# A change to a kernel

A Trainium2 kernel in raw Bass. Each change is traced through the code before it is run; then its result is given, and at the end why.

## The inputs

From the reference program:

~~~python
D_MODEL = 1024
BATCH = 1
SEQ = 512
DEPTH = 2
MLA_HEADS = 6
MLA_Q_RANK = 384
MLA_KV_RANK = 256
MLA_NOPE = 64
MLA_ROPE = 32
MLA_QK = MLA_NOPE + MLA_ROPE
MLA_V = 64
DIFF_HEADS = 4
DIFF_QK = 64
DIFF_V = 2 * DIFF_QK
GQA_HEADS = 6
GQA_KV_HEADS = 2
GQA_GROUP = GQA_HEADS // GQA_KV_HEADS
GQA_DIM = 64
GRID_W = 64
Q_BLOCK = 128
ROPE_THETA = 10000.0
EPS = 1e-6
FFN_HIDDEN = -(-(8 * D_MODEL) // (3 * 256)) * 256
IN_SIZES = [
    MLA_Q_RANK, MLA_KV_RANK, MLA_ROPE,
    DIFF_HEADS * 2 * DIFF_QK, DIFF_HEADS * 2 * DIFF_QK, DIFF_HEADS * DIFF_V,
    GQA_HEADS * GQA_DIM, GQA_KV_HEADS * GQA_DIM, GQA_KV_HEADS * GQA_DIM,
]
IN_WIDTH = sum(IN_SIZES)
IN_OFFSETS = [int(v) for v in np.cumsum(IN_SIZES)[:-1]]
MIX_WIDTH = MLA_HEADS * MLA_V + DIFF_HEADS * DIFF_V + GQA_HEADS * GQA_DIM
DEPTH_2 = 1
CTX_LEN = 256
CHUNK = 64
GLA_HEADS = 4
GLA_DK = D_MODEL // 2
GLA_DV = D_MODEL
GLA_DK_HEAD = GLA_DK // GLA_HEADS
GLA_DV_HEAD = GLA_DV // GLA_HEADS
GLA_RANK = 16
def setup_inputs(seed=0):
    out = dict(first_inputs(seed))
    for name, value in second_inputs(seed + 1).items():
        if name != "x":
            out[name + "_2"] = value
    return out
def setup_inputs(seed=0):
    import zlib
    import numpy as np
    out = dict(_drawn_inputs(seed))
    spreads = {}
    factors = {'mla_q_norm': 8.0,
     'mla_kv_norm': 5.486,
     'mla_q_gain': 8.0,
     'mla_k_gain': 8.0,
     'gqa_q_gain': 8.0,
     'gqa_k_gain': 8.0,
     'mlstm_conv_w_2': 7.554,
     'mlstm_conv_b_2': 8.0,
     'mlstm_norm_g_2': 3.428}
    for name, (base, spread) in spreads.items():
        noise = np.random.default_rng([zlib.crc32(name.encode()), seed]).standard_normal(out[name].shape)
        drawn = base * np.exp(spread * noise) if base else spread * noise
        out[name] = jnp.asarray(drawn.astype(out[name].dtype))
    for name, factor in factors.items():
        out[name] = (out[name] * factor).astype(out[name].dtype)
    return out
~~~

## The kernel

This version passes the check below. Parts that the changes do not touch are left out, as marked.

~~~python
import numpy as np
from contextlib import ExitStack
import concourse.bass as bass
from concourse import mybir
F32 = mybir.dt.float32
ALU = mybir.AluOpType
ACT = mybir.ActivationFunctionType
AX = mybir.AxisListType
D, S, L, P = 1024, 512, 2, 128
KT, TT = D // P, S // P
EPS = 1e-6
AH, AR, AC, AN, AQK, AV = 6, 384, 256, 64, 96, 64
# ... lines 13 to 17 left out
FF = 2816
FT = FF // P
CT = 256 // P
NH2, DK, DV = 4, 128, 256
CH = 64
# ... lines 23 to 30 left out
class Program:
    def __init__(self, engine, chain=None):
        self.e, self.chain, self.seen = engine, chain, {}
    def more(self, sem, k=1):
        self.seen[sem] = self.seen.get(sem, 0) + k
        self.e.wait_ge(sem, self.seen[sem])
    def do(self, ins, sem=None):
        sem = sem or self.chain
        ins.then_inc(sem, 1)
        self.more(sem)
    def also(self, sem):
        self.e.sem_inc(sem, 1)
class Banks:
    def __init__(self, banks, filled, emptied):
        self.banks, self.filled, self.emptied, self.n = banks, filled, emptied, 0
    def fill(self, engine):
        if self.n >= len(self.banks):
            engine.wait_ge(self.emptied, self.n - len(self.banks) + 1)
        self.n += 1
        return self.banks[(self.n - 1) % len(self.banks)]
    def take(self, engine):
        self.n += 1
        engine.wait_ge(self.filled, self.n)
        return self.banks[(self.n - 1) % len(self.banks)]
def build(nc, A, out):
    ctx = ExitStack()
    with ctx:
        def sb(name, shape, dt=F32):
            return ctx.enter_context(nc.sbuf_tensor(name, shape, dt))
# ... lines 60 to 70 stand in the diff
        eps = sb("eps", [P, 1])
        ropeA = C[:, 0:256].rearrange("p (a b c) -> p a b c", a=4, b=2)
        ropeB = C[:, 256:768].rearrange("p (a b c) -> p a b c", a=4, b=2)
        ropeG = C[:, 768:1280].rearrange("p (a b c) -> p a b c", a=4, b=2)
# ... lines 75 to 78 left out
        fg = sb("fg", [P, L, 2 * KT + 5])
# ... lines 80 to 82 left out
        cvec = sb("cvec", [P, KT, 2])
        bada = sb("bada", [P, 48])
# ... lines 85 to 89 left out
        mod = sb("mod", [P, 48, 2])
        gm = sb("gm", [P, 3, KT])
# ... lines 92 to 103 left out
        nmax = sb("nmax", [P, 4])
        rsum = sb("rsum", [P, 4])
        rinv = sb("rinv", [P, 4])
        ss = sb("ss", [P, TT, 16])
        rs = sb("rs", [P, TT, 16])
# ... lines 109 to 114 stand in the diff
        vtmp = R[:, 10752:11904].rearrange("p (a c) -> p a c", a=2)
# ... lines 116 to 124 stand in the diff
        mixT = QK[:, 0:10, :]
        A_SLOTS = list(range(8)) + list(range(16, 20))
        VA, VB, VG = 0, AH * AV, AH * AV + BH * BV
        Y = R[:, 0:4096].rearrange("p (a c) -> p a c", a=KT)
# ... lines 129 to 187 left out
        ctxin = R[:, 14208:16256].rearrange("p (t c) -> p t c", t=CT)
# ... lines 189 to 194 left out
        w_in = [sem(f"w_in{i}") for i in range(NSLOT)]
        read_by = []
        a_full, a_free = sem("a_full"), sem("a_free")
        d_full, d_free = sem("d_full"), sem("d_free")
        s_full, s_max, s_exp = sem("s_full"), sem("s_max"), sem("s_exp")
        act_step, dve_step, pool_step = sem("act_step"), sem("dve_step"), sem("pool_step")
        setup = sem("setup")
        sq_ready = sem("sq_ready")
        root_ready = sem("root_ready")
        xn_ready = sem("xn_ready")
        x_ready = sem("x_ready")
        c_ready = sem("c_ready")
        csq_ready = sem("csq_ready")
        hsq_ready, hsq_used = sem("hsq_ready"), sem("hsq_used")
        ss_ready, rt_ready = sem("ss_ready"), sem("rt_ready")
# ... lines 210 to 215 stand in the diff
        out_done = sem("out_done")
        vec_in, tab_in, ctx_in, wup_zero = sem("vec_in"), sem("tab_in"), sem("ctx_in"), sem("wup_zero")
        cs_ready, mod_ready = sem("cs_ready"), sem("mod_ready")
        ctx_ready = sem("ctx_ready")
        z_ready, min_ready, ln_ready, b_ready, b2_ready = sem("z_ready"), sem("min_ready"), sem("ln_ready"), sem("b_ready"), sem("b2_ready")
# ... lines 221 to 230 left out
        def slot(i, k, c, off=0):
            return ring[:, i, off:off + k * c].rearrange("p (k c) -> p k c", k=k)
        def cols(w, a, b):
            return w.rearrange("(k p) c -> p k c", p=P)[:, :, a:b]
# ... lines 235 to 242 stand in the diff
            yield lambda i: [(slot(i, KT, b), cols(w, c1, c1 + b))]
            yield lambda i: [(slot(i, KT, b), cols(w, c1 + b, c1 + 2 * b))]
            yield lambda i: [(slot(i, KT, 512), cols(w, 0, 512))]
            yield lambda i: [(slot(i, KT, c1 - 512), cols(w, 512, c1))]
            yield lambda i: [(slot(i, KT, b), cols(w, c1 + 2 * b, c1 + 3 * b))]
# ... lines 248 to 265 stand in the diff
        def second_pieces():
            w = A["w_in_2"][0]
            yield lambda i: [(slot(i, KT, 32), cols(w, O_LR, O_LR + 32))]
            for o in (O_GLA, O_ML):
                if o is O_ML:
                    yield lambda i: [(slot(i, KT, 16), cols(w, O_GATES, O_GATES + 16))]
                for h in range(NH2):
                    yield lambda i, h=h, o=o: [
                        (slot(i, KT, DK, 0), cols(w, o[0] + h * DK, o[0] + (h + 1) * DK)),
                        (slot(i, KT, DK, KT * DK), cols(w, o[1] + h * DK, o[1] + (h + 1) * DK)),
                        (slot(i, KT, DV, 2 * KT * DK), cols(w, o[2] + h * DV, o[2] + (h + 1) * DV))]
                    yield lambda i, h=h, o=o: [(slot(i, KT, DV), cols(w, o[3] + h * DV, o[3] + (h + 1) * DV))]
            for m in range(KT):
                yield lambda i, m=m: [
                    (slot(i, KT, P, n * KT * P), cols(src, a + m * P, a + (m + 1) * P))
# ... lines 281 to 292 stand in the diff
            u = ap.unsqueeze(at)
            return u.broadcast_to([*u.shape[:at], n, *u.shape[at + 1:]])
        def norm_rope_A(pg, e, l, t, tmp):
            for j in range(2):
                Tq = T[:, t, j * 576:(j + 1) * 576].rearrange("p (h d) -> p h d", h=AH)
                pg.do(e.tensor_tensor(Tq, Tq, bc(rsA[:, t, j * 6:(j + 1) * 6], AQK, 2), ALU.mult))
                pg.do(e.tensor_tensor(Tq, Tq, bc(gA[:, l, j, :], AH, 1), ALU.mult))
# ... lines 300 to 317 left out
        def finish_act(act, ap, ab, f):
            ysb = R[:, 14208:14208 + TT * D].rearrange("p (t c) -> p t c", t=TT)
            for t in range(TT):
                for half in range(2):
                    bank = ab.take(act)
                    ap.do(f(ysb[:, t, half * 512:(half + 1) * 512], bank[:, :], ACT.Copy), a_free)
            act.dma_start(out[0].rearrange("(t p) c -> p t c", p=P), ysb).then_inc(out_done, 16)
        block = ctx.enter_context(nc.Block())
        @block.gpsimd
        def _(pool):
            pg = Program(pool, pool_step)
            n = 0
            def small(dst, src):
                nonlocal n
# ... lines 332 to 338 stand in the diff
            small(linit[:, :, :], A["c_linit"])
            for l in range(L):
                for j, (q, dim, dst) in enumerate([("mla_q_gain", AQK, gA), ("diff_q_gain", BD, gB), ("gqa_q_gain", GD, gG)]):
                    small(dst[:, l, 0, :], rows(A[q][l], dim))
                    small(dst[:, l, 1, :], rows(A[q.replace("_q_", "_k_")][l], dim))
                small(gO[:, l, :], rows(A["diff_out_gain"][l], BV))
                for j, nm in enumerate(["diff_lq1", "diff_lk1", "diff_lq2", "diff_lk2"]):
                    small(lq[:, l, j, :], rows(A[nm][l], BD))
                at = 0
                for nm, k in [("attn_norm", KT), ("ffn_norm", KT), ("mla_q_norm", 3), ("mla_kv_norm", 2)]:
# ... lines 349 to 352 left out
            def vector(dst, src):
                nonlocal n2
                pool.dma_start(dst, src, allow_slow_non_contiguous=True).then_inc(vec_in, 16)
# ... lines 356 to 361 left out
            for j, nm in enumerate(["norm1_g_2", "norm2_g_2", "final_g_2", "gla_norm_g_2", "mlstm_norm_g_2"]):
                vector(vec2[:, j, :], by_feature(A[nm] if nm == "final_g_2" else A[nm][0]))
            for j in range(3):
                vector(convw[:, j, :], by_feature(A["mlstm_conv_w_2"][0, j]))
            vector(convb[:, :], by_feature(A["mlstm_conv_b_2"][0]))
            for d in range(2):
                vector(bdec[:, d, :], by_feature(A["gla_b_dec_2"][0, d]))
            vector(bgate[:, :], A["mlstm_b_gate_2"][0].rearrange("g h -> h g"))
            assert n2 == N_VEC, n2
            for l in range(L):
                pg.more(inv_ready)
                for t in range(TT):
                    norm_rope_A(pg, nc.gpsimd, l, t, ptmp)
            pg.more(x_ready, KT * 2 * L)
            pool.dma_start(ctxin, A["ctx_2"][0].rearrange("(t p) c -> p t c", p=P)).then_inc(ctx_in, 16)
            pool.dma_start(tribias, A["c_tribias"]).then_inc(tab_in, 16)
            pool.dma_start(tri, A["c_tri"]).then_inc(tab_in, 16)
            pool.dma_start(pick, A["c_pick"]).then_inc(tab_in, 16)
            pg.do(nc.gpsimd.memset(wup, 0.0))
            for d in range(2):
                pool.dma_start(wup[d * RANK:(d + 1) * RANK, d, :], A["gla_w_up_2"][0, d]).then_inc(tab_in, 16)
        @block.tensor
        def _(pe):
            pp = Program(pe)
            ab, db = Banks(A_BANKS, a_full, a_free), Banks(D_BANKS, d_full, d_free)
            piece = 0
            got = [0] * NSLOT
            def weights(dmas=1):
                nonlocal piece
                i = piece % NSLOT
                got[i] += 16 * dmas
                pe.wait_ge(w_in[i], got[i])
                piece += 1
                return i
            def mm(o, a, b, first, last):
                return nc.tensor.matmul(o, a, b, start=first, stop=last)
            def group(ring_, o, pairs):
                for k, (a, b) in enumerate(pairs):
                    ins = mm(o, a, b, k == 0, k == len(pairs) - 1)
                return ins
            def transposes(views, rows_):
                bank = ab.fill(pe)
                for t, v in enumerate(views):
                    ins = nc.tensor.transpose(bank[0:rows_, t * P:(t + 1) * P], v, ident[:, :])
                ins.then_inc(a_full, 1)
# ... lines 407 to 410 left out
            def square_sum(k0, k1, src, ready):
                bank = ab.fill(pe)
                for k in range(k0, k1):
                    pp.more(ready)
                    ins = mm(bank[:, :], ones[:, :], src(k), k == k0, k == k1 - 1)
                ins.then_inc(a_full, 1)
            unit = 0
            def tokens(ring_, act, K, w, c, n):
                for t in range(TT):
                    bank = ring_.fill(pe)
                    group(ring_, bank[:, 0:n], [(act(k)[:, t * P:(t + 1) * P], w[:, k, c:c + n]) for k in range(K)]) \
                        .then_inc(ring_.filled, 1)
            def attend(units):
# ... lines 424 to 426 left out
                def scores(j):
                    q, k, _ = units[j]
                    mm(S_BANKS[(u0 + j) % 2][:, :], q, k, True, True).then_inc(s_full, 1)
# ... lines 430 to 433 left out
                for j in range(N):
# ... lines 435 to 443 left out
                    group(db, bank[:, 0:n], [(PTb[:, u % 2, s * P:(s + 1) * P], V[:, s, vs[0]:vs[1]]) for s in range(TT)]) \
                        .then_inc(d_full, 1)
                unit += N
            X = lambda k: xn[:, k, :]
            def layer(l):
# ... lines 449 to 455 left out
                for m in range(4):
                    bank = ab.fill(pe)
                    group(ab, bank[:, :], [(slot(i, KT, 512)[:, k, m * P:(m + 1) * P], X(k)) for k in range(KT)]).then_inc(a_full, 1)
                read_by.append((a_full, ab.n))
                i = weights()
                w = slot(i, KT, c1 - 512)
                bank = ab.fill(pe)
                group(ab, bank[:, :], [(w[:, k, 0:P], X(k)) for k in range(KT)]).then_inc(a_full, 1)
                tokens(ab, X, KT, w, P, RD)
                read_by.append((a_full, ab.n))
                square_sum(0, 3, lambda k: QK[:, k, :], csq_ready)
                square_sum(3, 5, lambda k: QK[:, k, :], csq_ready)
                for n in (512, GH * GD, 2 * GK * GD):
# ... lines 469 to 474 stand in the diff
                pp.more(c_ready, 5)
                i = weights()
                for half in range(2):
                    tokens(ab, lambda k: cT[:, k, :], 3, slot(i, 3, 576), half * 288, 288)
                read_by.append((a_full, ab.n))
                i = weights()
                for half in range(2):
                    tokens(ab, lambda k: cT[:, 3 + k, :], 2, slot(i, 2, 768), half * 384, 384)
                read_by.append((a_full, ab.n))
# ... lines 484 to 498 left out
                pe.wait_ge(d_free, db.n)
                for f in (0, 1, 2, 7, 8, 9):
                    transposes([O[:, t, f * P:(f + 1) * P] for t in range(TT)], P)
                pp.more(o_ready, TT)
# ... lines 503 to 505 left out
                for a, e in WO:
                    i = weights()
                    w = slot(i, 10, e - a)
                    for m in range((e - a) // P):
                        bank = db.fill(pe)
                        group(db, bank[:, :], [(w[:, k, m * P:(m + 1) * P], mixT[:, k, :]) for k in range(10)]).then_inc(d_full, 1)
# ... lines 512 to 544 stand in the diff
            def job(ring_, o, pairs):
                bank = ring_.fill(pe)
                group(ring_, o(bank), pairs).then_inc(ring_.filled, 1)
            pe.wait_ge(ctx_in, 16)
            for kp in range(4):
                bank = ab.fill(pe)
                for k in range(2):
                    for t in range(CT):
                        ins = nc.tensor.transpose(bank[:, k * 256 + t * P:k * 256 + (t + 1) * P],
                                                  ctxin[:, t, (2 * kp + k) * P:(2 * kp + k + 1) * P], ident[:, :])
                ins.then_inc(a_full, 1)
            bank = ab.fill(pe)
            for k in range(KT):
                pp.more(sq_ready)
                ins = mm(bank[:, 0:256], ones[:, :], Xc(k), k == 0, k == KT - 1)
            ins.then_inc(a_full, 1)
            square_sum(0, KT, X, sq_ready)
            pp.more(xn_ready, 2 * KT)
            i = weights()
            w = slot(i, KT, 32)
            job(ab, lambda b: b[0:32, 0:256], [(w[:, k, :], Xc(k)) for k in range(KT)])
            job(ab, lambda b: b[0:32, :], [(w[:, k, :], X(k)) for k in range(KT)])
            read_by.append((a_full, ab.n))
            pe.wait_ge(tab_in, 80)
            def project(mlstm, part):
                if part == 0:
                    i = weights(3)
                    wq, wk, wv = (slot(i, KT, DK, 0), slot(i, KT, DK, KT * DK), slot(i, KT, DV, 2 * KT * DK))
                    job(ab, lambda b: b[:, :], [(wq[:, k, :], X(k)) for k in range(KT)])
# ... lines 574 to 590 left out
            def key_transposes(src):
                for a, n in ((0, 4), (4, 2)):
                    bank = ab.fill(pe)
                    for t in range(n):
                        ins = nc.tensor.transpose(bank[:, t * P:(t + 1) * P], src[:, (a + t) * P:(a + t + 1) * P], ident[:, :])
                    ins.then_inc(a_full, 1)
            def gla_scan(h, d):
# ... lines 598 to 600 left out
                for j in range(TT):
                    ins = mm(bank[:, j * P:(j + 1) * P], ki[:, d, j * P:(j + 1) * P], qd[:, d, j * P:(j + 1) * P], True, True)
                ins.then_inc(d_full, 1)
                key_transposes(kd[:, d, :])
                pe.wait_ge(a_free, ab.n)
                for c in gla_order(d)[:-1]:
                    b_, t = c % 2 * CH, c // 2
# ... lines 608 to 610 left out
                for j in range(TT):
                    bank = db.fill(pe)
                    mm(bank[:, 0:DV], SC[:, d, j, :], v_[:, CT + j, 0:DV], True, False)
                    for half in range(2):
                        s_ = gla_order(d).index(4 + 2 * j + half)
                        ins = mm(bank[half * CH:(half + 1) * CH, 0:DV], qd[:, d, j * P + half * CH:j * P + (half + 1) * CH],
                                 ST[:, s_, 0:DV], False, True)
                    ins.then_inc(d_full, 1)
            def head_outputs():
                pp.more(og_normed)
                for m in range(2):
                    bank = db.fill(pe)
                    for t in range(TT):
                        ins = nc.tensor.transpose(bank[:, t * P:(t + 1) * P], og[:, t, m * P:(m + 1) * P], ident[:, :])
                    ins.then_inc(d_full, 1)
# ... lines 626 to 652 left out
            for d in range(2):
                for j in range(TT):
                    o = (d * TT + j) * NH2
                    ins = nc.tensor.transpose(bank[:, o:o + NH2], rM[d][:, 256 + j * P:256 + (j + 1) * P], ident[0:NH2, 0:NH2])
            ins.then_inc(d_full, 1)
            def mlstm_scan(h, d):
                q_, k_, v_, _ = head(h)
                if d == 0:
                    pp.more(mqk_ready)
                    bank = ab.fill(pe)
                    for j in range(TT):
                        ins = mm(bank[:, j * P:(j + 1) * P], k_[:, 256 + j * P:256 + (j + 1) * P], q_[:, j * P:(j + 1) * P], True, True)
                    ins.then_inc(a_full, 1)
# ... lines 666 to 669 left out
                mm(bank[:, 256:262], sel, mrow[:, d, 3, :], True, True).then_inc(d_full, 1)
                job(db, lambda b: b[:, :], [(sel, rWI[d][:, :])])
                bank = db.fill(pe)
                for j in range(TT):
                    mm(bank[:, j * P:(j + 1) * P], sel, rE[d][:, j * P:(j + 1) * P], True, False)
                    ins = mm(bank[:, j * P:(j + 1) * P], rA[d][:, j * P:(j + 1) * P], sel, False, True)
                ins.then_inc(d_full, 1)
# ... lines 677 to 713 left out
            for t in range(TT):
                for half in range(2):
                    bank = ab.fill(pe)
                    for f in range(4):
                        ins = nc.tensor.transpose(bank[:, f * P:(f + 1) * P], xn[:, half * 4 + f, t * P:(t + 1) * P], ident[:, :])
                    ins.then_inc(a_full, 1)
        @block.sync
        def _(sp):
            sp.dma_start(xin, A["x"][0].rearrange("(t p) c -> p t c", p=P)).then_inc(x_in, 16)
            sp.dma_start(ident[:, :], A["c_ident"][:, :]).then_inc(x_in, 16)
            n = 0
            def load(piece):
                nonlocal n
                i = n % NSLOT
                if n >= NSLOT:
                    sp.wait_ge(*read_by[n - NSLOT])
# ... lines 730 to 740 stand in the diff
            ap = Program(act, act_step)
            ab = Banks(A_BANKS, a_full, a_free)
            f = nc.scalar.activation
            for k in range(KT):
                bank = ab.take(act)
                ap.do(f(xT[:, k, :], bank[:, :], ACT.Copy), a_free)
                ap.also(x_ready)
            act.wait_ge(setup, 2)
            act.wait_ge(lam_dot, L)
            ap.do(f(lams[:, :, 2:4], lams[:, :, 0:2], ACT.Exp), lam_exp)
            act.wait_ge(vec_in, 16 * N_VEC)
# ... lines 752 to 757 stand in the diff
                    ap.do(f(xn[:, k, :], xT[:, k, :], ACT.Square), sq_ready)
                bank = ab.take(act)
                ap.do(f(PTb[:, 0, :], bank[:, :], ACT.Sqrt, bias=eps[:, :], scale=1.0 / D), a_free)
                ap.also(root_ready)
            def head_squares(src, n):
# ... lines 763 to 765 left out
                ap.do(f(SQ[:, sqn % 2, 0:n], src, ACT.Square), hsq_ready)
                sqn += 1
            def copy_out(dst, src, sem=None):
                ap.do(f(dst, src, ACT.Copy), sem)
# ... lines 770 to 783 left out
            def layer(l):
# ... lines 785 to 803 left out
                for t in range(TT):
                    bank = ab.take(act)
                    copy_out(V[:, t, VB:VB + 512], bank[:, :], a_free)
                for t in range(TT):
                    bank = ab.take(act)
                    copy_out(Tg[:, t, 0:384], bank[:, 0:384], a_free)
                    head_squares(Tg[:, t, 0:384], 384)
                for t in range(TT):
                    bank = ab.take(act)
                    copy_out(Tg[:, t, 384:512], bank[:, 0:128])
                    copy_out(V[:, t, VG:VG + 128], bank[:, 128:256], a_free)
# ... lines 815 to 820 stand in the diff
                for half in range(2):
                    for t in range(TT):
                        bank = ab.take(act)
                        copy_out(T[:, t, half * 288:(half + 1) * 288], bank[:, 0:288], a_free)
# ... lines 825 to 841 left out
                for h in range(12):
                    bank = ab.take(act)
                    copy_out(QK[0:96, A_SLOTS[h], :], bank[0:96, :], a_free)
# ... lines 845 to 847 left out
                for h in (0, 1, 2, 7, 8, 9, 3, 4, 5, 6):
                    bank = ab.take(act)
                    copy_out(mixT[:, h, :], bank[:, :], a_free)
# ... lines 851 to 862 stand in the diff
                bank = ab.take(act)
                ap.do(f(ctxT[:, 2 * kp:2 * kp + 2, :], bank[:, :].rearrange("p (k c) -> p k c", k=2), ACT.Copy), a_free)
            ap.also(ctx_ready)
            for k in range(KT):
                ap.do(f(U0[:, k, :], ctxT[:, k, :], ACT.Square), sq_ready)
            bank = ab.take(act)
            ap.do(f(PTb[:, 1, 0:256], bank[:, 0:256], ACT.Sqrt, bias=eps[:, :], scale=1.0 / D), a_free)
            ap.also(root_ready)
            norm_root(1, False)
            for a, n in ((0, 256), (256, 512)):
                bank = ab.take(act)
                copy_out(lrT[:, a:a + n], bank[0:32, 0:n], a_free)
            def evacuate_gla(h, part):
                q_, k_, v_, g_ = head(h)
                if part == 0:
# ... lines 878 to 880 left out
                    ap.do(f(q_, bank[:, :], ACT.Copy, scale=float(DK) ** -0.5), a_free)
                    for a, n in ((0, 256), (256, 512)):
                        bank = ab.take(act)
                        copy_out(k_[:, a:a + n], bank[:, 0:n], a_free)
# ... lines 885 to 892 left out
            def decay_exponents(h, d):
# ... lines 894 to 904 left out
                last = W3.rearrange("p (c l) -> p c l", l=CH)[:, :, CH - 1 if d == 0 else 0]
# ... lines 906 to 941 left out
            def evacuate_mlstm(h):
# ... lines 943 to 950 left out
                copy_out(raw[:, 773:1285], bank[:, :], a_free)
                ap.also(raw_ready)
                for t in range(6):
                    bank = ab.take(act)
                    copy_out(v_[:, t, 0:DV], bank[:, 0:DV], a_free)
                for m in range(2):
                    bank = ab.take(act)
                    ap.do(f(g_[:, m, :], bank[:, :], ACT.Sigmoid), a_free)
# ... lines 959 to 965 stand in the diff
                ap.do(f(rWK[d], rWK[d], ACT.Exp))
                ap.do(f(rWI[d], rWI[d], ACT.Exp))
                ap.do(f(mrow[:, d, 3, :], mrow[:, d, 2, :], ACT.Exp))
# ... lines 969 to 992 left out
        def _(dve):
# ... lines 994 to 1012 left out
            def norm_apply(gain, shift=None, dst=xn, src=xT, root=PTb[:, 0, :]):
                vp.more(root_ready)
                vp.do(v.reciprocal(root, root))
                for k in range(KT):
                    vp.do(v.scalar_tensor_tensor(dst[:, k, :], src[:, k, :], gain(k), root, ALU.mult, ALU.mult),
                          xn_ready if shift is None else None)
                    if shift is not None:
                        vp.do(v.tensor_scalar(dst[:, k, :], dst[:, k, :], shift(k), None, ALU.add), xn_ready)
            def first_gain(l, off):
                return lambda k: fg[:, l, off + k:off + k + 1]
# ... lines 1023 to 1062 left out
            def layer(l):
# ... lines 1064 to 1109 left out
                for t in range(TT):
                    o = O[:, t, 384:896]
                    vp.do(v.tensor_tensor(vtmp[:, 0, 0:512], o, o, ALU.mult))
                    vp.do(v.tensor_reduce(ssO[:, t, :], vtmp[:, 0, 0:512].rearrange("p (h d) -> p h d", h=BH), AX.X, ALU.add))
                vp.also(ss_ready)
                vp.more(rt_ready)
                vp.do(v.reciprocal(ssO[:, :, :], ssO[:, :, :]))
                for t in range(TT):
                    o = O[:, t, 384:896].rearrange("p (h d) -> p h d", h=BH)
                    vp.do(v.tensor_tensor(o, o, bc(ssO[:, t, :], BV, 2), ALU.mult))
                    vp.do(v.tensor_tensor(o, o, bc(gO[:, l, :], BH, 1), ALU.mult), o_ready)
                for m in range(KT):
# ... lines 1122 to 1148 stand in the diff
            norm_apply(lambda k: gm[:, 1, k:k + 1], lambda k: mod[:, sh1 + k, 1:2], U0, ctxT, PTb[:, 1, 0:256])
            norm_apply(lambda k: gm[:, 0, k:k + 1], lambda k: mod[:, sh1 + k, 0:1])
            vp.do(v.memset(SC, 0.0))
            dve.wait_ge(tab_in, 80)
            vp.do(v.memset(seg[:, :], 1.0))
            vp.do(v.memset(seg[:, 0:SEQ2:CH], 0.0))
            def decays(h, d):
                q_, k_, _, _ = head(h)
# ... lines 1157 to 1161 left out
                vp.do(v.tensor_tensor(W1, W1, W2, ALU.subtract))
# ... lines 1163 to 1165 left out
                last = b[:, :, CH - 1 if d == 0 else 0]
# ... lines 1167 to 1224 left out
            def rows(d):
# ... lines 1226 to 1232 left out
                last = P - 1 if d == 0 else 0
# ... lines 1234 to 1253 left out
            def convolve(h):
                q_, k_, v_, _ = head(h)
                vp.more(raw_ready)
                for dst, at_, n, c in ((q_, 0, 512, h), (k_[:, 0:256], 514, 256, NH2 + h), (k_[:, 256:768], 772, 512, NH2 + h)):
                    vp.do(v.tensor_scalar(dst, raw[:, at_ + 1:at_ + 1 + n], convw[:, 1, c:c + 1], convb[:, c:c + 1], ALU.mult, ALU.add))
                    vp.do(v.scalar_tensor_tensor(dst, raw[:, at_:at_ + n], convw[:, 0, c:c + 1], dst, ALU.mult, ALU.add))
                    last = v.scalar_tensor_tensor(dst, raw[:, at_ + 2:at_ + 2 + n], convw[:, 2, c:c + 1], dst, ALU.mult, ALU.add)
# ... lines 1261 to 1306 left out
            for m in range(KT):
                for n in range(2):
                    bank = db.take(dve)
                    vp.more(gate_ready)
                    vp.do(v.tensor_tensor((BR if n == 0 else vtmp2)[:, m if n == 0 else 0, :], Pb[:, n, :], bank[:, :], ALU.mult), d_free)
                    vp.also(gate_used)
                vp.do(v.tensor_tensor(BR[:, m, :], BR[:, m, :], vtmp2[:, 0, :], ALU.add), br_ready)
            for m in range(KT):
                bank = db.take(dve)
                xm = xT[:, m, :].rearrange("p (r c) -> p r c", c=64)
# ... lines 1317 to 1328 stand in the diff
    def cs(pos, dim):
        inv = (f(1) / np.power(f(10000.0), np.arange(0, dim, 2, dtype=f) / f(dim))).astype(f)
        ang = pos.astype(f)[:, None] * inv[None, :]
# ... lines 1332 to 1336 left out
    pos = np.arange(S)
# ... lines 1338 to 1371 left out
~~~

## The check

Each version is built for the chip and then run in the instruction-level simulator with its race detector on. The run must end, and the outputs must be finite and agree with the reference within bounds. A version can fail by a data race, a semaphore race, a deadlock, NaN or inf, wrong values, a read of memory that it has not written, or a refusal by the build. The simulator fills memory that was never written with NaN and refuses most reads of bytes that still belong to an earlier tile. The race detector takes semaphore waits and drains, with what follows from them, as order. Queue order serves between TensorE's matmuls and transposes, except in the row-tile case below; on another engine it does not order a compute instruction's write after an earlier compute instruction's read, whatever the distance. It also counts as data races, when nothing orders them, two engines on one PSUM bank and 32-partition quadrant, reads included; two matmuls from different row tiles of one tiling mode into one bank and quadrant; and two Pool instructions in which different Q7 cores both read or both write the same 16 partitions, the cores being counted from each operand's start partition. A wait on an engine's compute instruction covers its earlier compute instructions. Most reads of SBUF or PSUM bytes last written under another tensor's name are refused, padding included.

## Change 1, to the kernel above

~~~diff
--- before.py
+++ after.py
@@ -60,11 +60,6 @@
         def sem(name):
             return ctx.enter_context(nc.semaphore(name))
         xT = sb("xT", [P, KT, S])
-        U = sb("U", [P, KT, 768])
-        xn = U[:, :, 256:768]
-        NSLOT, SLOT = 3, 4096
-        ring = sb("ring", [P, NSLOT, SLOT])
-        R = sb("R", [P, 26496])
         C = sb("C", [P, 2944])
         ident = sb("ident", [P, P])
         ones = sb("ones", [P, P])
@@ -109,6 +104,23 @@
         rsA = sb("rsA", [P, TT, 12])
         ssO = sb("ssO", [P, TT, BH])
         krt = sb("krt", [P, TT, RD])
+        NSLOT, SLOT = 3, 4096
+        with ExitStack() as mixing:
+            U = mixing.enter_context(nc.sbuf_tensor("U", [P, KT, 768], F32))
+            R = mixing.enter_context(nc.sbuf_tensor("R", [P, 26624], F32))
+            ring = mixing.enter_context(nc.sbuf_tensor("ring", [P, NSLOT, SLOT], F32))
+        xn = U[:, :, 256:768]
+        FR = mybir.dt.float32r
+        xH = sb("xH", [P, KT, S], FR)
+        xL0 = sb("xL0", [P, KT // 2, S], FR)
+        hH = sb("hH", [P, FT, S], FR)
+        hL = sb("hL", [P, FT, S], FR)
+        xL1 = sb("xL1", [P, KT // 2, S], FR)
+        kept = sb("kept", [P, 2048])
+        FP = 2 * KT * P
+        raws = sb("raws", [P, 2, FP])
+        wH = sb("wH", [P, 2, FP], FR)
+        wL = sb("wL", [P, 2, FP], FR)
         T = R[:, 0:4608].rearrange("p (t c) -> p t c", t=TT)
         Tg = R[:, 4608:6656].rearrange("p (t c) -> p t c", t=TT)
         V = R[:, 6656:10752].rearrange("p (t c) -> p t c", t=TT)
@@ -116,9 +128,8 @@
         ptmp = R[:, 11904:13056].rearrange("p (a c) -> p a c", a=2)
         SQ = R[:, 13056:14208].rearrange("p (a c) -> p a c", a=2)
         QK = R[:, 14208:24448].rearrange("p (a c) -> p a c", a=20)
-        Pb = R[:, 24448:25472].rearrange("p (a c) -> p a c", a=2)
-        PTb = R[:, 25472:26496].rearrange("p (a c) -> p a c", a=2)
-        hT = R[:, 0:FT * S].rearrange("p (a c) -> p a c", a=FT)
+        Pb = R[:, 24576:25600].rearrange("p (a c) -> p a c", a=2)
+        PTb = R[:, 25600:26624].rearrange("p (a c) -> p a c", a=2)
         O = U[:, :, :].rearrange("p a c -> p (a c)")[:, 0:TT * MIX].rearrange("p (t c) -> p t c", t=TT)
         xin = R[:, 0:TT * D].rearrange("p (t c) -> p t c", t=TT)
         cT = QK[:, 8:13, :]
@@ -210,6 +221,8 @@
         inv_ready = sem("inv_ready")
         bT_ready, gT_ready, aT_ready = sem("bT_ready"), sem("gT_ready"), sem("aT_ready")
         o_ready = sem("o_ready")
+        raw_in = [sem("raw_in0"), sem("raw_in1")]
+        wh_ready, wl_ready, half_read = sem("wh_ready"), sem("wl_ready"), sem("half_read")
         silu_ready, silu_used = sem("silu_ready"), sem("silu_used")
         h_ready = sem("h_ready")
         lam_dot, lam_exp = sem("lam_dot"), sem("lam_exp")
@@ -235,8 +248,12 @@
         c0 = AR + AC
         c1 = c0 + RD
         WO = [(0, 384), (384, 768), (768, 1024)]
-        GU = 256
-        NGU = FF // GU
+        HK = FT // 2
+        NF = FT + 2 * KT
+        FFN_W = [(A["w_gate_up"][0], A["w_down"][0]), (A["w_gate_up"][1], A["w_down"][1]),
+                 (A["w_ffn_in_2"][0], A["w_ffn_out_2"][0])]
+        f_by = []
+        before = []
         def layer_pieces(l):
             w = A["w_in"][l]
             b = BH * BV
@@ -248,18 +265,12 @@
             g = c1 + 3 * b
             yield lambda i: [(slot(i, KT, GH * GD), cols(w, g, g + GH * GD))]
             yield lambda i: [(slot(i, KT, 2 * GK * GD), cols(w, g + GH * GD, IN_W))]
+            for a in range(NADA):
+                yield ada_piece(l * NADA + a)
             yield lambda i: [(slot(i, 3, AH * AQK), cols(A["mla_w_uq"][l], 0, AH * AQK))]
             yield lambda i: [(slot(i, 2, AH * 128), cols(A["mla_w_ukv"][l], 0, AH * 128))]
             for a, e in WO:
                 yield lambda i, a=a, e=e: [(slot(i, 10, e - a), cols(A["w_o"][l], a, e))]
-            for j in range(NGU):
-                yield lambda i, j=j: [
-                    (slot(i, KT, GU, n * KT * GU), cols(A["w_gate_up"][l], n * FF + j * GU, n * FF + (j + 1) * GU))
-                    for n in range(2)]
-                if j < NADA:
-                    yield ada_piece(l * NADA + j)
-            for m in range(KT):
-                yield lambda i, m=m: [(slot(i, FT, P), cols(A["w_down"][l], m * P, (m + 1) * P))]
         def ada_piece(a):
             return lambda i: [(slot(i, KT, 512), cols(A["w_ada_2"][0], a * 512, (a + 1) * 512))]
         NADA = 6 * D // 512 // L
@@ -281,12 +292,6 @@
                     for n, (src, a) in enumerate(((w, O_BR), (A["w_br_gla_2"][0], 0), (w, O_BR + D), (A["w_br_mlstm_2"][0], 0)))]
             for j in range(2):
                 yield lambda i, j=j: [(slot(i, KT, 512), cols(A["w_out_2"][0], j * 512, (j + 1) * 512))]
-            for j in range(NGU):
-                yield lambda i, j=j: [
-                    (slot(i, KT, GU, n * KT * GU), cols(A["w_ffn_in_2"][0], n * FF + j * GU, n * FF + (j + 1) * GU))
-                    for n in range(2)]
-            for m in range(KT):
-                yield lambda i, m=m: [(slot(i, FT, P), cols(A["w_ffn_out_2"][0], m * P, (m + 1) * P))]
         N_CONST = 4 + L * (6 + 1 + 4 + 4)
         N_VEC = 3 + 5 + 3 + 1 + 2 + 1
         def bc(ap, n, at):
@@ -332,7 +337,7 @@
                 pool.dma_start(dst, src, allow_slow_non_contiguous=True).then_inc(const_in, 16)
                 n += 1
             def rows(src, count):
-                return src.rearrange("(o c) -> o c", o=1).broadcast_to([P, count]) if False else src.partition_broadcast(P)
+                return src.partition_broadcast(P)
             small(ropeA[:, :, :, :], A["c_ropeA"])
             small(ropeB[:, :, :, :], A["c_ropeB"])
             small(ropeG[:, :, :, :], A["c_ropeG"])
@@ -469,6 +474,16 @@
                     i = weights()
                     tokens(ab, X, KT, slot(i, KT, n), 0, n)
                     read_by.append((a_full, ab.n))
+                for a in range(NADA):
+                    i = weights()
+                    if l == 0 and a == 0:
+                        pp.more(cs_ready)
+                    bank = ab.fill(pe)
+                    for m in range(4):
+                        ins = group(ab, bank[:, 2 * m:2 * m + 2],
+                                    [(slot(i, KT, 512)[:, k, m * P:(m + 1) * P], cvec[:, k, :]) for k in range(KT)])
+                    ins.then_inc(a_full, 1)
+                    read_by.append((a_full, ab.n))
                 pp.more(bT_ready, TT)
                 for h in range(8):
                     transposes([T[:, t, h * P:(h + 1) * P] for t in range(TT)], P)
@@ -512,33 +527,42 @@
                     read_by.append((d_full, db.n))
                 ffn(l)
             def ffn(l):
+                before.append(len(read_by))
                 square_sum(0, KT, lambda k: xn[:, k, :], sq_ready)
-                pp.more(xn_ready, KT)
-                for j in range(NGU):
-                    i = weights(2)
-                    for m in range(2):
+                def products(o, w, act_h, act_l, ks, first, last, on_tile=None):
+                    for k in ks:
+                        if on_tile:
+                            on_tile(k)
+                        wh, wl = w
+                        mm(o, wh(k), act_h(k), first and k == ks[0], False)
+                        mm(o, wh(k), act_l(k), False, False)
+                        ins = mm(o, wl(k), act_h(k), False, last and k == ks[-1])
+                    return ins
+                xl = lambda k: (xL0 if k < KT // 2 else xL1)[:, k % (KT // 2), :]
+                for q in range(NF):
+                    g = l * NF + q
+                    pe.wait_ge(wl_ready, g + 1)
+                    if q < FT:
                         for n, b_ in ((0, ab), (1, db)):
-                            w = slot(i, KT, GU, n * KT * GU)
+                            w = [(lambda k, t=t: t[:, g % 2, (n * KT + k) * P:(n * KT + k + 1) * P]) for t in (wH, wL)]
                             bank = b_.fill(pe)
-                            group(b_, bank[:, :], [(w[:, k, m * P:(m + 1) * P], X(k)) for k in range(KT)]).then_inc(b_.filled, 1)
-                    read_by.append((d_full, db.n))
-                    if l < L and j < NADA:
-                        i = weights()
-                        if l == 0 and j == 0:
-                            pp.more(cs_ready)
-                        bank = db.fill(pe)
-                        for m in range(4):
-                            ins = group(db, bank[:, 2 * m:2 * m + 2],
-                                        [(slot(i, KT, 512)[:, k, m * P:(m + 1) * P], cvec[:, k, :]) for k in range(KT)])
-                        ins.then_inc(d_full, 1)
-                        read_by.append((d_full, db.n))
-                pp.more(h_ready, FT)
-                for m in range(KT):
-                    i = weights()
-                    w = slot(i, FT, P)
-                    bank = db.fill(pe)
-                    group(db, bank[:, :], [(w[:, k, :], hT[:, k, :]) for k in range(FT)]).then_inc(d_full, 1)
-                    read_by.append((d_full, db.n))
+                            products(bank[:, :], w, lambda k: xH[:, k, :], xl, list(range(KT)), True, True,
+                                     (lambda k: pp.more(xn_ready)) if q == 0 and n == 0 else None).then_inc(b_.filled, 1)
+                        f_by.append((d_full, db.n))
+                    else:
+                        a = (q - FT) % 2
+                        w = [(lambda k, t=t: t[:, g % 2, (k - a * HK) * P:(k - a * HK + 1) * P]) for t in (wH, wL)]
+                        if a == 0:
+                            bank = db.fill(pe)
+                        ins = products(bank[:, :], w, lambda k: hH[:, k, :], lambda k: hL[:, k, :],
+                                       list(range(a * HK, (a + 1) * HK)), a == 0, a == 1,
+                                       (lambda k: pp.more(h_ready)) if q < FT + 2 else None)
+                        if a == 0:
+                            ins.then_inc(half_read, 1)
+                            f_by.append((half_read, l * KT + (q - FT) // 2 + 1))
+                        else:
+                            ins.then_inc(d_full, 1)
+                            f_by.append((d_full, db.n))
             for l in range(L):
                 layer(l)
             Xc = lambda k: U0[:, k, :]
@@ -730,11 +754,30 @@
                 for dst, src in piece(i):
                     sp.dma_start(dst, src).then_inc(w_in[i], 16)
                 n += 1
+            def load_ffn(l):
+                up_down = FFN_W[l]
+                sp.wait_ge(*read_by[n - 1])
+                for q in range(NF):
+                    g = l * NF + q
+                    if q >= 2:
+                        sp.wait_ge(wl_ready, g - 1)
+                    r = raws[:, g % 2, :]
+                    if q < FT:
+                        for a in range(2):
+                            sp.dma_start(r[:, a * KT * P:(a + 1) * KT * P].rearrange("p (k c) -> p k c", k=KT),
+                                         cols(up_down[0], a * FF + q * P, a * FF + (q + 1) * P)).then_inc(raw_in[g % 2], 16)
+                    else:
+                        m, a = (q - FT) // 2, (q - FT) % 2
+                        sp.dma_start(r[:, 0:HK * P].rearrange("p (k c) -> p k c", k=HK),
+                                     cols(up_down[1], m * P, (m + 1) * P)[:, a * HK:(a + 1) * HK, :]).then_inc(raw_in[g % 2], 16)
+                sp.wait_ge(*f_by[(l + 1) * NF - 1])
             for l in range(L):
                 for piece in layer_pieces(l):
                     load(piece)
+                load_ffn(l)
             for piece in second_pieces():
                 load(piece)
+            load_ffn(L)
             sp.wait_ge(out_done, 16)
         @block.scalar
         def _(act):
@@ -752,6 +795,7 @@
             ap.do(f(cvec[:, :, :], cvec[:, :, :], ACT.Silu), cs_ready)
             unit = 0
             sqn = 0
+            raw_count = [0, 0]
             def norm_root(n, fresh):
                 for k in range(KT):
                     ap.more(x_ready)
@@ -815,6 +859,9 @@
                     head_squares(Tg[:, t, 384:512], 128)
                 ap.more(ss_ready)
                 ap.do(f(rs[:, :, 0:8], ss[:, :, 0:8], ACT.Sqrt, bias=eps[:, :], scale=1.0 / GD), rt_ready)
+                for a in range(l * NADA, (l + 1) * NADA):
+                    bank = ab.take(act)
+                    copy_out(mod[:, 4 * a:4 * a + 4, :], bank[:, 0:8].rearrange("p (a b) -> p a b", b=2), a_free)
                 for h in range(8):
                     bank = ab.take(act)
                     copy_out(QK[:, h, :], bank[:, :], a_free)
@@ -851,12 +898,24 @@
                 ffn_silu(l)
             def ffn_silu(l):
                 norm_root(1, False)
-                for j in range(FT):
-                    bank = ab.take(act)
-                    if l * FT + j >= 2:
-                        act.wait_ge(silu_used, l * FT + j - 1)
-                    ap.do(f(Pb[:, j % 2, :], bank[:, :], ACT.Silu), a_free)
-                    ap.also(silu_ready)
+                def split_high(q):
+                    g = l * NF + q
+                    act.wait_ge(*(f_by[g - 2] if q >= 2 else read_by[before[l] - 1]))
+                    raw_count[g % 2] += 32 if q < FT else 16
+                    act.wait_ge(raw_in[g % 2], raw_count[g % 2])
+                    n = FP if q < FT else HK * P
+                    ap.do(f(wH[:, g % 2, 0:n], raws[:, g % 2, 0:n], ACT.Copy), wh_ready)
+                split_high(0)
+                split_high(1)
+                for q in range(NF):
+                    if q < FT:
+                        bank = ab.take(act)
+                        if l * FT + q >= 2:
+                            act.wait_ge(silu_used, l * FT + q - 1)
+                        ap.do(f(Pb[:, q % 2, :], bank[:, :], ACT.Silu), a_free)
+                        ap.also(silu_ready)
+                    if q + 2 < NF:
+                        split_high(q + 2)
             for l in range(L):
                 layer(l)
             for kp in range(4):
@@ -959,7 +1018,6 @@
                 ap.more(conv_ready)
                 ap.do(f(q_, q_, ACT.Silu))
                 ap.do(f(k_, k_, ACT.Silu), mqk_ready)
-            ap.more(b_ready) if False else None
             evacuate_mlstm(0)
             for d in range(2):
                 ap.more(rows_ready)
@@ -1122,27 +1180,50 @@
                     bank = db.take(dve)
                     vp.do(v.tensor_tensor(xT[:, m, :], xT[:, m, :], bank[:, :], ALU.add), d_free)
                     vp.also(x_ready)
-                norm_apply(first_gain(l, KT))
+                ffn_norm(first_gain(l, KT))
                 ffn_products(l)
-                for m in range(KT):
-                    bank = db.take(dve)
-                    vp.do(v.tensor_tensor(xT[:, m, :], xT[:, m, :], bank[:, :], ALU.add), d_free)
-                    vp.also(x_ready)
+                ffn_sums(l, lambda m, bank: vp.do(v.tensor_tensor(xT[:, m, :], xT[:, m, :], bank[:, :], ALU.add), d_free))
+            def ffn_norm(gain, shift=None):
+                vp.more(root_ready)
+                vp.do(v.reciprocal(PTb[:, 0, :], PTb[:, 0, :]))
+                for k in range(KT):
+                    t = PTb[:, 1, :]
+                    vp.do(v.scalar_tensor_tensor(t, xT[:, k, :], gain(k), PTb[:, 0, :], ALU.mult, ALU.mult))
+                    if shift is not None:
+                        vp.do(v.tensor_scalar(t, t, shift(k), None, ALU.add))
+                    split(xH[:, k, :], (xL0 if k < KT // 2 else xL1)[:, k % (KT // 2), :], t, xn_ready)
+            def split(high, low, value, sem):
+                vp.do(v.tensor_copy(high, value))
+                vp.do(v.tensor_tensor(low, value, high.bitcast(F32), ALU.subtract), sem)
+            def split_low(l, q):
+                g = l * NF + q
+                vp.more(wh_ready)
+                n = FP if q < FT else HK * P
+                vp.do(v.tensor_tensor(wL[:, g % 2, 0:n], raws[:, g % 2, 0:n], wH[:, g % 2, 0:n].bitcast(F32), ALU.subtract), wl_ready)
             def ffn_products(l):
+                split_low(l, 0)
+                split_low(l, 1)
                 for j in range(FT):
                     bank = db.take(dve)
                     vp.more(silu_ready)
-                    vp.do(v.tensor_tensor(hT[:, j, :], Pb[:, j % 2, :], bank[:, :], ALU.mult), d_free)
+                    t = PTb[:, 1, :]
+                    vp.do(v.tensor_tensor(t, Pb[:, j % 2, :], bank[:, :], ALU.mult), d_free)
                     vp.also(silu_used)
-                    vp.also(h_ready)
-                    if l < L and j % 2 == 1 and j // 2 < NADA:
-                        a = (l * NADA + j // 2) * 4
-                        bank = db.take(dve)
-                        vp.do(v.tensor_tensor(mod[:, a:a + 4, :], bank[:, 0:8].rearrange("p (a b) -> p a b", b=2),
-                                              bc(bada[:, a:a + 4], 2, 2), ALU.add), d_free)
+                    split_low(l, j + 2)
+                    split(hH[:, j, :], hL[:, j, :], t, h_ready)
+            def ffn_sums(l, add):
+                for m in range(KT):
+                    if FT + 2 * m + 2 < NF:
+                        split_low(l, FT + 2 * m + 2)
+                    bank = db.take(dve)
+                    add(m, bank)
+                    vp.also(x_ready)
+                    if FT + 2 * m + 3 < NF:
+                        split_low(l, FT + 2 * m + 3)
             for l in range(L):
                 layer(l)
             sh1, sc1, g1, sh2, sc2, g2 = range(0, 48, KT)
+            vp.do(v.tensor_tensor(mod[:, :, :], mod[:, :, :], bc(bada[:, :], 2, 2), ALU.add))
             for j, (g, sc, c) in enumerate(((0, sc1, 0), (0, sc1, 1), (1, sc2, 0))):
                 vp.do(v.scalar_tensor_tensor(gm[:, j, :], mod[:, sc:sc + KT, c], 1.0, vec2[:, g, :], ALU.add, ALU.mult))
             vp.more(ctx_ready)
@@ -1317,12 +1398,10 @@
                 vp.do(v.scalar_tensor_tensor(xm, bank[:, :].rearrange("p (c r) -> p r c", r=8), mod[:, g1 + m, 0:1], xm,
                                              ALU.mult, ALU.add), d_free)
                 vp.also(x_ready)
-            norm_apply(lambda k: gm[:, 2, k:k + 1], lambda k: mod[:, sh2 + k, 0:1])
+            ffn_norm(lambda k: gm[:, 2, k:k + 1], lambda k: mod[:, sh2 + k, 0:1])
             ffn_products(L)
-            for m in range(KT):
-                bank = db.take(dve)
-                vp.do(v.scalar_tensor_tensor(xT[:, m, :], bank[:, :], mod[:, g2 + m, 0:1], xT[:, m, :], ALU.mult, ALU.add), d_free)
-                vp.also(x_ready)
+            ffn_sums(L, lambda m, bank: vp.do(v.scalar_tensor_tensor(
+                xT[:, m, :], bank[:, :], mod[:, g2 + m, 0:1], xT[:, m, :], ALU.mult, ALU.add), d_free))
             norm_apply(lambda k: vec2[:, 2, k:k + 1])
 def constants():
     f = np.float32
~~~

### Trace

1. Hunks in order.
- Allocation: `U`, `R` (now 26624 wide) and `ring` open inside `with ExitStack() as mixing`, which closes; then `xH`, `xL0`, `hH`, `hL`, `xL1`, `kept`, `raws`, `wH`, `wL`.
- `Pb`, `PTb` move to R 24576..26624; `hT` goes.
- New semaphores `raw_in` (two), `wh_ready`, `wl_ready`, `half_read`.
- Piece generators: FFN pieces leave, ada pieces move behind the GQA pieces; lists `f_by`, `before`.
- Pool `rows`: dead branch removed.
- PE: ada groups on `ab`; `ffn` uses three float32r products per tile.
- SP: `load_ffn`.
- ACT: ada copies into `mod`, `split_high`; one no-op removed.
- DVE: `ffn_norm`, `split`, `split_low`, `ffn_sums`, one addition of `bada`.

2. Addresses in bytes from the start of `U`. U is 8·768·4 = 24576, R is 106496 (ends 131072), ring is 49152 (ends 180224). The second set: xH 0..16384, xL0 ..24576, hH ..69632, hL ..114688, xL1 ..122880, kept ..131072, raws ..147456, wH ..163840, wL ..180224. The totals are equal, so only 512 bytes are added (R's growth). In R floats: hH is 0..11264, hL is 11264..22528, xL1 is 22528..24576, and `kept` shields Pb and PTb. Raws, wH and wL are ring slots 0, 1 and 2.

3. Does xH overwrite the squares while PE reads them? `ffn_norm` begins with `vp.more(root_ready)`, which ACT raises after taking the bank of `square_sum`. All reads of `xn` are over. The next layer's squares over xH wait on `x_ready`, raised after a down product, which follows every up product on PE. Ordered.

4. Ring hand-over. `sp.wait_ge(*read_by[n - 1])` waits for the last piece's matmuls, and PE's earlier instructions are covered, so raws may be written. ACT's first wH write waits on `read_by[before[l] - 1]`, the same entry. wL follows `wh_ready`. On return, `sp.wait_ge(*f_by[(l + 1) * NF - 1])` waits for the last PE product, and the reads of raws lie behind `wl_ready`. No gap.

5. Counts. NF = 22 + 16 = 38, even, so g%2 = q%2. q=0: two DMAs give raw_in[0] = 32, and ACT waits 32. q=2: SP waits wl_ready ≥ 1, ACT waits 64. q=22: one DMA, HK·P = 1408 columns, count 352+16 = 368 on both sides. q=37: raw_in[1] reaches 480 in layer 0. The DMAs of one q are issued only after those of the preceding q on that parity were consumed, so no early increment can satisfy a wait.

6. Can the FFN lock? q=0: wl_ready 1 comes from `split_low(l, 0)` after the norm; xn_ready is raised eight times. ACT runs silu 0, then `split_high(2)` waits `f_by[g-2]`, the up product of q=0. DVE multiplies, then `split_low(l, 2)`. At j=21 DVE does split_low 23. Down: PE q=22 waits h_ready for k 0..10 and raises `half_read`; that frees split_high 24, which DVE awaits at m=0 before taking its bank. PE q=23 has wl_ready 24 already and waits the other eleven h_ready. At m=7 the guards 38<38 and 39<38 stop. It advances.

7. Temporaries. t = PTb[:, 1, :] is DVE-only in the FFN, each step waited by `vp.do`. Pb is guarded by `silu_used` ≥ l·22+q-1. Later ACT's `f(PTb[:, 1, 0:256], ...Sqrt` follows split_high 25, which waits on q=23, which waited every h_ready. Closed. Both matmul operands are float32r and the outputs are fp32; the subtractions read at most one PSUM input.

8. Ada. Six pieces per layer are yielded after the 2·GK·GD piece, and PE consumes six there; ACT takes six `ab` banks after `ss_ready`. Within a group, four column ranges each start with a flag that clears the bank's bits (PSUM page of the Trainium skill), but each range finishes its k loop before the next starts, so nothing accumulates afterwards. `bada` is now added once, before `gm` reads `mod`.

9. The aliased R has other tenants. Who writes R floats 11264..22528 while hL lives there? Formerly hT ended at 11264, so anything above was free during the FFN. The declaration is `ctxin = R[:, 14208:16256]`, and Pool writes it with `pool.dma_start(ctxin, ...).then_inc(ctx_in, 16)` after `pg.more(x_ready, KT * 2 * L)`. That wait is for 8·2·2 = 32.

10. Counting `x_ready`: ACT raises it KT = 8 times at the initial transposes (`ap.also(x_ready)`). Layer 0 adds 8 after w_o and 8 in `ffn_sums`: 24. Layer 1's w_o residuals bring 32. Layer 1's FFN sums would bring 40. So Pool is released before layer 1's FFN, exactly when mixT becomes free. No printed Pool line has consumed x_ready before, and those left out in the block cannot be seen; the printed multiplier suits the former layout.

11. Overlap: ctxin's offset into hL is 14208-11264 = 2944 floats, that is slot 5 column 384, through 16256-11264 = 4992, slot 9 column 384. DVE's `split(hH[:, j, :], hL[:, j, :], t, h_ready)` at j = 5..9 in layer 1 writes those bytes, and PE reads them in the down products. Does DVE or PE wait on ctx_in before that? PE's `pe.wait_ge(ctx_in, 16)` stands after both layers; the printed FFN lines on DVE, ACT and SP have no such wait. Pool's DMA waits on nothing after 32. Neither direction is ordered, on any schedule.

12. Consequence beyond the race: the ctxin DMA (1 MiB, about 6 µs by the DMA page of the Trainium skill) would normally land before j=5, so hL then destroys the context rows, and PE's transposes of `ctxin` would later read bytes last written under the name hL. That read comes later than the unordered DVE write. The homes of tribias, tri, pick and wup are left out and are not needed.

13. Weighing: address sums, ring hand-over, counts and the FFN pipeline hold. The fault is the unchanged prefetch of ctxin into space that hL now occupies during layer 1's FFN. The forecast is a data race between Pool's DMA and DVE's low-half writes, met at hL slot 5.

Verdict before the run: it fails with a data race (chance of passing: 5 in 100).

### Result

The version failed with a data race.

~~~text
RaceCondition: Single-core race (core 0)
WRITE(hL) without proper synchronization with prior op WRITE(R) that updates ctx_in to 16, but this WRITE only waited on ctx_in >= 0. The prior op is SDMA packets on SWDGE queue 0 (qPoolDynamic) engines 0,1,2,3,4,5,6,7,8,9,10,11,12,13,14,15 (#49 on engine 0).
Prior Instruction I-264 :  PL DMACopy wait:S[x_ready]>=32 out=[dt.float32@R_set+14208:[[26624, 128], [1024, 2], [1, 1024]]] in=[dt.float32@in_ctx_2_set:[[1024, 128], [131072, 2], [1, 1024]]] queue=qPoolDynamic mode=Copy oob_is_err=True cce_op=AluOpType.bypass single_packet=False ant_dge_precooked=False  update:S[ctx_in]+=16
Current Instruction I-18498 : DVE TensorTensor wait:S[dve_step]>=465 out=[dt.float32r@hL_set+2560:[[11264, 128], [1, 512]]] in=[dt.float32@R_set+26112:[[26624, 128], [1, 512]], dt.float32@hH_set+2560:[[11264, 128], [1, 512]]] op=AluOpType.subtract  update:S[h_ready]++1
~~~

## Trying a fix

Steps 9 to 11 found this. I-264 is Pool's `ctxin` load, released at `x_ready` 32; I-18498 is the DVE write of `hL` slot 5 (offset 2560 = 5·512), inside which `ctxin` starts. The load has to wait for layer 1's FFN, count 40.

~~~diff
--- before.py
+++ after.py
@@ -378,5 +378,5 @@
                 for t in range(TT):
                     norm_rope_A(pg, nc.gpsimd, l, t, ptmp)
-            pg.more(x_ready, KT * 2 * L)
+            pg.more(x_ready, KT * (2 * L + 1))
             pool.dma_start(ctxin, A["ctx_2"][0].rearrange("(t p) c -> p t c", p=P)).then_inc(ctx_in, 16)
             pool.dma_start(tribias, A["c_tribias"]).then_inc(tab_in, 16)
~~~

Count 40 is raised after DVE takes the last down product of layer 1, so every write and read of `hL` precedes the loads. The count is reached without Pool, and PE and DVE wait on `ctx_in` and `tab_in` afterwards, so no cycle arises. The tables and `wup` move behind the same wait. The main risk is an unexecuted second half, where left-out tenants of `R` or `U` may meet the new tensors. Chance of passing: 85 in 100.

The patched version passed the check.

The pass shows that a wait for 40 is enough to order `ctxin`. "every write and read of `hL`" is too wide: `ffn(L)` writes `hL` again later. "without Pool" is too wide as well: both layers need Pool's `norm_rope_A`, but that work stands before the wait, so there is still no cycle. The fault is cured, but the tables and `wup`, whose homes are left out, lose their overlap with layer 1's FFN too; no run shows that they need this. The patched version was not run on a chip.

## Why change 1 failed

The rule, that two writes to the same bytes need an order, comes from the check. Before the change the lines were protected by space, not by a wait: `hT = R[:, 0:FT * S]` ended at float 11264, below the start of `ctxin`, so the copy could run beside layer 1's FFN.

A chip can be harmed: if DVE's writes land last, the context rows are lost, and if the DMA lands between DVE's writes and PE's last reads of those slots, PE reads context rows in place of low halves (not run).

The trace in hindsight. Steps 9 to 11 decided it, and the message confirms the `ctxin` range, the count and the first slot. One remark is too wide: step 9 says that anything above float 11264 was free during the FFN, but `Pb` and `PTb` at 24448 to 26496 were in use there; the verdict does not rest on it. Step 10 noted left-out Pool lines; the message settles that wait at 32. Step 12's landing before j=5 is a guess about timing that no run shows. Its second fault, the loss of the context rows that PE's transposes of `ctxin` read, is absent from the patched version, where the copy follows layer 1's last use of `hL`, and PE reads `ctxin` before `ffn(L)` writes `hL` again.

To carry over. When a change places new buffers over a region that was partly idle, list every view of that region, prefetches on other queues included, and recount what each prefetch's semaphore wait guarantees about the new occupant's writes and reads.
